# A change to a kernel

A Trainium2 kernel in Tile. Each change is traced through the code before it is run; then its result is given, and at the end why.

## The inputs

From the reference program:

~~~python
D_MODEL = 1024
BATCH = 1
SEQ = 256
DEPTH = 2
HEAD_DIM = 64
A_HEADS = 4
A_KEY_DIM = 64
A_VAL_DIM = 64
A_CHUNK = 16
B_CHANNELS = 256
B_KERNEL = 31
C_HEADS = 4
C_PATTERNS = ((128, 1), (512, 4), (2048, 16))
C_BLOCK = 64
D_HEADS = 4
D_KV_HEADS = 2
D_HALF_WINDOW = 128
ROPE_THETA = 500000.0
ROPE_DIM = HEAD_DIM // 4
FFN_DIM = 2816
N_EXPERTS = 8
TOP_K = 2
EXPERT_DIM = 3584
MOE_BLOCK = 128
A_WIDTH = A_HEADS * A_VAL_DIM
B_WIDTH = B_CHANNELS
C_WIDTH = C_HEADS * HEAD_DIM
D_WIDTH = D_HEADS * HEAD_DIM
MIX_WIDTH = A_WIDTH + B_WIDTH + C_WIDTH + D_WIDTH
IN_SIZES = (A_HEADS * A_KEY_DIM, A_HEADS * A_KEY_DIM, A_HEADS * A_KEY_DIM, A_WIDTH, A_WIDTH,
            B_CHANNELS, B_CHANNELS,
            C_WIDTH, C_WIDTH, C_WIDTH,
            D_WIDTH, D_KV_HEADS * HEAD_DIM, D_KV_HEADS * HEAD_DIM)
IN_WIDTH = sum(IN_SIZES)
DEEPNORM_ALPHA = (2 * DEPTH) ** 0.25
DEEPNORM_BETA = (8 * DEPTH) ** -0.25
LN_EPS = 1e-5
RMS_EPS = 1e-6
NEG_INF = -1e30
def setup_inputs(seed: int = 0) -> dict:
    key = jax.random.key(seed)
    ks = jax.random.split(key, 24)
    nrm = lambda k, shape, scale: jax.random.normal(k, shape, jnp.float32) * scale
    n_dense = (DEPTH + 1) // 2
    n_moe = DEPTH // 2
    return {
        "x": nrm(ks[0], (BATCH, SEQ, D_MODEL), 1.0),
        "c": nrm(ks[1], (BATCH, D_MODEL), 1.0),
        "positions": jnp.broadcast_to(jnp.arange(SEQ, dtype=jnp.int32), (BATCH, SEQ)),
        "w_ada": nrm(ks[2], (DEPTH, D_MODEL, 6 * D_MODEL), 0.1 * D_MODEL ** -0.5),
        "b_ada": nrm(ks[3], (DEPTH, 6 * D_MODEL), 0.01),
        "w_in": nrm(ks[4], (DEPTH, D_MODEL, IN_WIDTH), D_MODEL ** -0.5),
        "w_out": nrm(ks[5], (DEPTH, MIX_WIDTH, D_MODEL), DEEPNORM_BETA * MIX_WIDTH ** -0.5),
        "a_lower_bound": nrm(ks[6], (DEPTH, A_HEADS * A_KEY_DIM), 0.5),
        "a_norm_w": 1.0 + nrm(ks[7], (DEPTH, A_VAL_DIM), 0.02),
        "b_conv_w": nrm(ks[8], (DEPTH, B_KERNEL, B_CHANNELS), B_KERNEL ** -0.5),
        "b_conv_b": nrm(ks[9], (DEPTH, B_CHANNELS), 0.02),
        "b_norm_w": 1.0 + nrm(ks[10], (DEPTH, B_CHANNELS), 0.02),
        "b_norm_b": nrm(ks[11], (DEPTH, B_CHANNELS), 0.02),
        "d_sink": nrm(ks[12], (DEPTH, D_HEADS), 1.0),
        "ln_w": 1.0 + nrm(ks[13], (DEPTH, 2, D_MODEL), 0.02),
        "ln_b": nrm(ks[14], (DEPTH, 2, D_MODEL), 0.02),
        "ffn_w_up": nrm(ks[15], (n_dense, D_MODEL, 2 * FFN_DIM), D_MODEL ** -0.5),
        "ffn_w_down": nrm(ks[16], (n_dense, FFN_DIM, D_MODEL), DEEPNORM_BETA * FFN_DIM ** -0.5),
        "moe_router": nrm(ks[17], (n_moe, D_MODEL, N_EXPERTS), D_MODEL ** -0.5),
        "moe_w_up": nrm(ks[18], (n_moe, N_EXPERTS, D_MODEL, 2 * EXPERT_DIM), D_MODEL ** -0.5),
        "moe_w_down": nrm(ks[19], (n_moe, N_EXPERTS, EXPERT_DIM, D_MODEL), DEEPNORM_BETA * EXPERT_DIM ** -0.5),
    }
def setup_inputs(seed=0):
    import zlib
    import numpy as np
    out = dict(_drawn_inputs(seed))
    spreads = {}
    factors = {'b_ada': 3.317,
     'a_lower_bound': 4.691,
     'a_norm_w': 23.037,
     'b_conv_b': 4.759,
     'b_norm_w': 23.973,
     'b_norm_b': 8.0,
     'd_sink': 70.593}
    for name, (base, spread) in spreads.items():
        noise = np.random.default_rng([zlib.crc32(name.encode()), seed]).standard_normal(out[name].shape)
        drawn = base * np.exp(spread * noise) if base else spread * noise
        out[name] = __import__('jax').numpy.asarray(drawn.astype(out[name].dtype))
    for name, factor in factors.items():
        out[name] = (out[name] * factor).astype(out[name].dtype)
    return out
~~~

## The kernel

This version passes the check below. Parts that the changes do not touch are left out, as marked.

~~~python
import math
from contextlib import ExitStack
import numpy as np
import concourse.bass as bass
from concourse import mybir
F32 = mybir.dt.float32
F32R = mybir.dt.float32r
I32 = mybir.dt.int32
U32 = mybir.dt.uint32
U8 = mybir.dt.uint8
AF = mybir.ActivationFunctionType
ALU = mybir.AluOpType
AX = mybir.AxisListType
P = 128
S = 256
NB = S // P
D = 1024
KD = D // P
DEPTH = 2
NH = 4
HD = 64
CONV = 31
PAD = CONV // 2
ROPE = 16
HR = ROPE // 2
THETA = 500000.0
FFN = 2816
NE = 8
EDIM = 3584
FB = 256
NFB = FFN // FB
NEB = EDIM // FB
ALPHA = (2 * DEPTH) ** 0.25
LN_EPS = 1e-5
RMS_EPS = 1e-6
NEG = -1e30
RING = 10
RAW = 4
AHEAD = 1
PAIRS = 5
PROJ = (1, 0)
MIX = (6, 3)
FEED = (2, 2, 2, 3, 3, 3, 3, 3, 3, 3, 0)
PACKED = 4 * P + HR
SMALL = 5 * P + HR + HD
LEVELS = (1, 2, 4, 8, 16, 32)
def shape_constants():
    t = np.arange(S)
    d = np.abs(t[:, None] - t[None, :])
    mult = (d <= 64).astype(np.int64) + (t[:, None] % 4 == t[None, :] % 4) + (t[:, None] % 16 == t[None, :] % 16)
    with np.errstate(divide="ignore"):
        bias_c = np.where(mult > 0, 8.0 * np.log(np.maximum(mult, 1)), 8.0 * NEG).astype(np.float32)
    bias_d = np.where(d <= 128, 0.0, 8.0 * NEG).astype(np.float32)
    bias = np.stack([bias_c, bias_d]).reshape(2, NB, P, S).transpose(2, 0, 1, 3)
    s, u = np.meshgrid(np.arange(P), np.arange(P), indexing="ij")
    masks = []
    for h in LEVELS:
        same = (s // (2 * h)) == (u // (2 * h))
        masks.append(same & (s // h % 2 != u // h % 2))
    masks.append(s == u)
    masks = np.stack(masks, axis=1).astype(np.float32)
    inv = (np.float64(THETA) ** (-np.arange(HR) * (2.0 / ROPE))).astype(np.float32)
    small = np.zeros((P, SMALL), np.float32)
    small[:, 0:P] = np.eye(P)
    small[:, P:2 * P] = s < u
    small[:, 2 * P:3 * P] = 1.0
# ... lines 67 to 71 left out
    return {
        "k_bias": np.ascontiguousarray(bias),
        "k_masks": np.ascontiguousarray(masks),
        "k_small": small,
    }
def lay_out(i):
# ... lines 78 to 81 left out
    o["pos"] = n["positions"].reshape(NB, P).T
    o["w_ada"] = n["w_ada"].reshape(DEPTH, D, 6, KD, P).transpose(0, 2, 3, 4, 1).reshape(DEPTH, 6, KD // 2, 2, P, D).transpose(0, 1, 2, 4, 3, 5)
    o["b_ada_c"] = n["b_ada"].reshape(DEPTH, 6, KD, P).transpose(3, 0, 1, 2)
    cols = np.arange(3072)
    aq, aff, afb, ai, ag, bv, bg, cq, ck, cv = [cols[256 * j:256 * j + 256] for j in range(10)]
# ... lines 87 to 90 left out
    o["w_in"] = n["w_in"][:, :, order].reshape(DEPTH, 2, 4, P, 6, 512).transpose(0, 4, 1, 3, 2, 5)
    o["w_out"] = n["w_out"].reshape(DEPTH, 4, 2, P, D).transpose(0, 1, 3, 2, 4)
    lb = n["a_lower_bound"].reshape(DEPTH, NH, HD).transpose(2, 0, 1)
    o["lb"] = np.concatenate([lb, lb], axis=0)
    o["a_norm_w"] = n["a_norm_w"]
    cw = n["b_conv_w"].reshape(DEPTH, CONV, 2, P).transpose(3, 0, 2, 1)
    cb = [n[k].reshape(DEPTH, 2, P).transpose(2, 0, 1)[..., None] for k in ("b_conv_b", "b_norm_w", "b_norm_b")]
    o["conv"] = np.concatenate([cw] + cb, axis=3)
    o["sink"] = n["d_sink"].reshape(1, DEPTH * NH)
    ln = np.stack([n["ln_w"], n["ln_b"]], axis=2)
    o["ln"] = ln.reshape(DEPTH, 2, 2, D)
    o["ln_c"] = ln.reshape(DEPTH, 2, 2, KD, P).transpose(4, 0, 1, 2, 3)
    def up(w, nb):
        lead = w.shape[:-2]
        w = w.reshape(*lead, 2, 4, P, 2, nb, FB)
        k = len(lead)
        return w.transpose(*range(k), k + 4, k, k + 2, k + 1, k + 3, k + 5)
    o["f_up"] = up(n["ffn_w_up"][0], NFB)
    o["f_dn"] = n["ffn_w_down"][0].reshape(NFB, 2, P, D).transpose(0, 2, 1, 3)
    o["router"] = n["moe_router"][0].reshape(KD, P, NE).transpose(1, 0, 2)
    o["m_up"] = up(n["moe_w_up"][0], NEB)
    o["m_dn"] = n["moe_w_down"][0].reshape(NE, NEB, 2, P, D).transpose(0, 1, 3, 2, 4)
    o.update(shape_constants())
    return {k: np.ascontiguousarray(v) for k, v in o.items()}
OUTS = {"out": ((S, D), F32)}
def trunk(tc, a, dbg=None):
    nc = tc.nc
    ctx = ExitStack()
    V, A, T, G = nc.vector, nc.scalar, nc.tensor, nc.gpsimd
    const = ctx.enter_context(tc.tile_pool(name="const", bufs=1))
    base = ctx.enter_context(tc.tile_pool(name="base", bufs=1))
    sml = ctx.enter_context(tc.tile_pool(name="sml", bufs=2))
    psm = ctx.enter_context(tc.tile_pool(name="psm", bufs=1, space=bass.MemoryType.PSUM))
    psa = ctx.enter_context(tc.tile_pool(name="psa", bufs=2, space=bass.MemoryType.PSUM))
    def show(name, ap):
        if dbg is not None and name in dbg:
            nc.gpsimd.dma_start(a[name], ap)
    def bank(tag):
        return psm.tile([P, 512], F32, name=tag, bufs=count[tag])
    def acc2():
        return psa.tile([P, 2, 512], F32, name="acc")
    mix = ExitStack()
    work = mix.enter_context(tc.tile_pool(name="mix", bufs=1))
    count = {"pa": 2, "pb": 1, "pc": 1, "wp": 4, "hT": 4, "qS": 2, "FL": 2, "qk": 2, "qT": 2, "att": 2, "attT": 2,
             "aff": 2}
    def s4(name, tag, dt=F32):
        return work.tile([P, 1024], dt, name=name, tag=tag, bufs=count.get(tag, 1))
    def s2(name, tag):
        return work.tile([P, 512], F32, name=name, tag=tag, bufs=count.get(tag, 1))
    def s1(name, dt=F32):
        return base.tile([P, 256], dt, name=name, tag="k1", bufs=8)
    lo_, hi_ = slice(0, HD), slice(HD, P)
    sc = work.tile([P, D], F32, name="sc")
    nc.scalar.dma_start(sc, a["c"].to_broadcast([P, D]))
    small = const.tile([P, SMALL], F32, name="small")
    nc.scalar.dma_start(small, a["k_small"])
    ident, tri, ones = small[:, 0:P], small[:, P:2 * P], small[:, 2 * P:3 * P]
    slots, inv = small[:, 3 * P:4 * P], small[:, 4 * P:4 * P + HR]
    fold, place = small[:, PACKED:PACKED + HD], small[:, PACKED + HD:PACKED + HD + P]
    bac = const.tile([P, DEPTH, 6, KD], F32, name="bac")
    nc.scalar.dma_start(bac, a["b_ada_c"])
    x = const.tile([P, NB, D], F32, name="x")
    nc.scalar.dma_start(x, a["x"].rearrange("(b p) d -> p b d", p=P))
    lnc = const.tile([P, DEPTH, 2, 2, KD], F32, name="lnc")
    lbr = work.tile([P, DEPTH, NH], F32, name="lbr")
    mraw = s4("mraw", "FL")[:, 0:(len(LEVELS) + 1) * P].rearrange("p (m t) -> p m t", t=P)
    conv = work.tile([P, DEPTH, 2, CONV + 3], F32, name="conv")
    anw = work.tile([P, DEPTH, HD], F32, name="anw")
    pos = work.tile([P, NB], I32, name="pos")
    bias = work.tile([P, 2, NB, S], F32, name="bias")
    sink = const.tile([P, DEPTH * NH], F32, name="sink")
    rtr = const.tile([P, KD, NE], F32, name="rtr")
    def later_loads():
        for t, src in ((lnc, a["ln_c"]), (lbr, a["lb"]), (mraw, a["k_masks"]), (conv, a["conv"]), (pos, a["pos"]), (bias, a["k_bias"]),
                       (sink, a["sink"].to_broadcast([P, DEPTH * NH])), (rtr, a["router"])):
            nc.sync.dma_start(t, src)
        for l in range(DEPTH):
            nc.sync.dma_start(anw[:, l], a["a_norm_w"][l:l + 1, :].to_broadcast([P, HD]))
        V.tensor_copy(masks, mraw)
    def raw(name):
        return base.tile([P, 2048], F32, name=name, tag="raw", bufs=RAW)
    def split_w(src, name):
        w = raw(name)
        nc.sync.dma_start(w, src)
        return halves(w, name)
    def halves(w, name, at=None):
        out = []
        for j in range(2):
            wj = w[:, 1024 * j:1024 * j + 1024]
            if at is not None:
                pair = pairs[(2 * at + j) % PAIRS]
            else:
                pair = work.tile([P, 2, 1024], F32R, name=f"{name}{j}", tag="wp", bufs=count["wp"])
            split(pair[:, 0], pair[:, 1], wj)
            out.append((pair[:, 0], pair[:, 1]))
        return out
    def mm3(ps, xh, xl, wh, wl, first, last):
        T.matmul(ps, xh, wh, start=first, stop=False)
        T.matmul(ps, xh, wl, start=False, stop=False)
        T.matmul(ps, xl, wh, start=False, stop=last)
    def split(h, lo, src):
        A.copy(h, src)
        V.tensor_sub(lo, src, h.bitcast(F32))
    def rsqrt(v, eps, n):
        tile_ = lambda nm: s1(nm) if n == S else sml.tile([P, n], F32, name=nm, tag=f"{nm}{n}")
        ve, y, q = tile_("rs_v"), tile_("rs_y"), tile_("rs_q")
        V.tensor_scalar(ve, v, eps, None, op0=ALU.add)
        V.tensor_scalar(y.bitcast(U32), ve.bitcast(U32), 1, None, op0=ALU.logical_shift_right)
        V.tensor_scalar(y.bitcast(I32), y.bitcast(I32), -1.0, float(0x5F3759DF), op0=ALU.mult, op1=ALU.add)
        for _ in range(3):
            if n == 1:
                V.scalar_tensor_tensor(q, y, y[:, 0:1], ve, op0=ALU.mult, op1=ALU.mult)
            else:
                V.tensor_mul(q, y, y)
                V.tensor_mul(q, q, ve)
            V.tensor_scalar(q, q, -0.5, 1.5, op0=ALU.mult, op1=ALU.add)
            V.tensor_mul(y, y, q)
        return y
    def halves_T(name, tags=(("hT", "hT"), ("hT", "hT"))):
        return [[s4(f"{name}{q}{j}", tags[q][j], F32R).rearrange("p (k t) -> p k t", k=4) for j in range(2)] for q in range(2)]
    def affine(name, ps, q, cw, cb, n=P):
        t = s2(name, "aff")
        for j in range(4):
            k = 4 * q + j
            sl = slice(j * n, (j + 1) * n)
            if j % 2:
                A.activation(t[:, sl], ps[:, sl], AF.Identity, scale=cw[:, k:k + 1], bias=cb[:, k:k + 1])
            else:
                V.tensor_scalar(t[:, sl], ps[:, sl], cw[:, k:k + 1], cb[:, k:k + 1], op0=ALU.mult, op1=ALU.add)
        return t
    def transposed(src, b, q):
        ps = bank("pa")
        for j in range(4):
            k = 4 * q + j
            T.transpose(ps[:, j * P:(j + 1) * P], src[:, k * P:(k + 1) * P], ident)
        return ps
    def to_T(src, b, q, hT, cw, cb):
        t = affine("hTf", transposed(src, b, q), q, cw, cb)
        h, lo = [u[:, :, b * P:(b + 1) * P] for u in hT[q]]
        split(h, lo, t.rearrange("p (j t) -> p j t", j=4))
    A.activation(sc, sc, AF.Silu)
    mods = {}
    def ada_steps(todo):
        for l, piece in todo:
            c = mods[l, piece] = const.tile([P, KD], F32, name=f"mod{l}{piece}")
            for k in range(0, KD, 2):
                w = raw("wada")
                nc.sync.dma_start(w, a["w_ada"][l, piece, k // 2].rearrange("p j d -> p (j d)"))
                for i in range(2):
                    wi = w[:, D * i:D * i + D]
                    V.tensor_tensor_reduce(wi, wi, sc, 1.0, 0.0, ALU.mult, ALU.add, c[:, k + i:k + i + 1])
                if k == KD - 2:
                    V.scalar_tensor_tensor(c, c, float(piece in (1, 2, 4, 5)), bac[:, l, piece], op0=ALU.add, op1=ALU.add)
                yield
    ada = ada_steps([(0, 1), (0, 0), (0, 2), (0, 4), (0, 3), (0, 5), (1, 1), (1, 0), (1, 2), (1, 4), (1, 3), (1, 5)])
    def feed(n):
        for _ in range(n):
            next(ada, None)
    def gate_rows(l, piece, c):
        last = (l, piece) == (DEPTH - 1, 5)
        r = (base if last else work).tile([P, D], F32, name=f"gate{l}{piece}", tag="glast" if last else "gate", bufs=1)
        for h in range(2):
            diag = s2("gdiag", "aff")
            V.tensor_mul(diag.rearrange("p (k t) -> p k t", k=4), ident[:, None, :].to_broadcast([P, 4, P]),
                         c[:, 4 * h:4 * h + 4, None].to_broadcast([P, 4, P]))
            ps = bank("pc")
            T.matmul(ps, ones, diag, start=True, stop=True)
            A.copy(r[:, 512 * h:512 * h + 512], ps)
        return r
    def ln_cols(l, j, sc1, sh):
        cw, cb = [const.tile([P, KD], F32, name=f"{n}{l}{j}") for n in ("cw", "cb")]
        V.tensor_mul(cw, lnc[:, l, j, 0], sc1)
        V.tensor_mul(cb, lnc[:, l, j, 1], sc1)
        V.tensor_add(cb, cb, sh)
        return cw, cb
    def residual(b, y, g1):
        t = s4("ln_t", "qk")
        V.tensor_mul(t, y, g1)
        xb = x[:, b]
        V.scalar_tensor_tensor(xb, xb, ALPHA, t, op0=ALU.mult, op1=ALU.add)
        st = sml.tile([P, 2, 6], F32, name="bn_st")
        for q in range(2):
            V.bn_stats(st[:, q], xb[:, 512 * q:512 * q + 512])
        mv = sml.tile([P, 2], F32, name="bn_mv")
        V.bn_aggr(mv, st)
        return mv, rsqrt(mv[:, 1:2], LN_EPS, 1)
    def normalise(b, mv, r):
        xh = s4("ln_xh", "qT")
        V.tensor_scalar(xh, x[:, b], mv[:, 0:1], r, op0=ALU.subtract, op1=ALU.mult)
        return xh
    def norm_affine(l, j, xn):
        for q in range(2):
            n = slice(512 * q, 512 * q + 512)
            wb = []
            for r in range(2):
                t = base.tile([P, 512], F32, name="lnr", tag="lnr", bufs=2)
                nc.gpsimd.dma_start(t, a["ln"][l, j, r:r + 1, n].to_broadcast([P, 512]))
                wb.append(t)
            for b in range(NB):
                G.tensor_mul(x[:, b, n], xn[b][:, n], wb[0])
                G.tensor_add(x[:, b, n], x[:, b, n], wb[1])
    cos = work.tile([P, NB, HR], F32, name="cos")
    sin = work.tile([P, NB, HR], F32, name="sin")
    def rotary_tables():
        pf = sml.tile([P, NB], F32, name="posf")
        V.tensor_copy(pf, pos)
        an = sml.tile([P, NB, HR], F32, name="ang")
        for b in range(NB):
            V.tensor_scalar(an[:, b], inv, pf[:, b:b + 1], None, op0=ALU.mult)
        n_i = sml.tile([P, NB, HR], I32, name="n_i")
        n_f = sml.tile([P, NB, HR], F32, name="n_f")
        V.tensor_scalar(n_f, an, 1.0 / (2 * math.pi), None, op0=ALU.mult)
        V.tensor_copy(n_i, n_f)
        V.tensor_copy(n_f, n_i)
# ... lines 305 to 307 left out
        for c in (c1, c2, c3):
            V.scalar_tensor_tensor(an, n_f, -c, an, op0=ALU.mult, op1=ALU.add)
        lim = 3.1415925
        V.tensor_scalar(an, an, lim, -lim, op0=ALU.min, op1=ALU.max)
        A.activation(sin, an, AF.Sin)
        A.activation(an, an, AF.Abs)
        V.tensor_scalar(an, an, -1.0, math.pi / 2, op0=ALU.mult, op1=ALU.add)
        A.activation(cos, an, AF.Sin)
    lbt = const.tile([P, NH], F32, name="lbt")
    direction = const.tile([P, 2], F32, name="direction")
    for j, rows in enumerate((lo_, hi_)):
        V.memset(direction[rows, j:j + 1], 1.0)
        V.memset(direction[rows, 1 - j:2 - j], 0.0)
    omlb = const.tile([P, NH], F32, name="omlb")
    def lower_bounds():
        m = sml.tile([P, NH], F32, name="lb_m")
        V.tensor_max(m, lbr[:, 0], lbr[:, 1])
        e = sml.tile([P, DEPTH, NH], F32, name="lb_e")
        for l in range(DEPTH):
            V.tensor_sub(e[:, l], lbr[:, l], m)
        A.activation(e, e, AF.Exp)
        V.tensor_add(m, e[:, 0], e[:, 1])
        V.reciprocal(m, m)
        for l in range(DEPTH):
            V.tensor_mul(e[:, l], e[:, l], m)
        V.tensor_add(lbt, e[:, 0], e[:, 1])
        V.tensor_sub(lbt, lbt, e[:, 0])
        V.tensor_scalar(omlb, lbt, -1.0, 1.0, op0=ALU.mult, op1=ALU.add)
    masks = work.tile([P, len(LEVELS) + 1, P], U8, name="masks")
    cu = work.tile([P, 2, S + 2 * PAD], F32, name="cu")
    for e in (0, PAD + S):
        V.memset(cu[:, :, e:e + PAD], 0.0)
    def mixer(l, hT, meanwhile):
        def weights(chunk):
            for q in range(2):
                for j, w in enumerate(split_w(a["w_in"][l, chunk, q], "win")):
                    for i in range(2):
                        yield 4 * q + 2 * j + i, [t[:, 512 * i:512 * i + 512] for t in w]
            feed(PROJ[l])
        def tokens(chunk, out):
            ac = acc2()
            ps = [ac[:, b] for b in range(NB)]
            for k, (wh, wl) in weights(chunk):
                for b in range(NB):
                    tb = slice(b * P, (b + 1) * P)
                    mm3(ps[b], *[t[:, k % 4, tb] for t in hT[k // 4]], wh, wl, k == 0, k == KD - 1)
            for b in range(NB):
                out(b, ps[b])
        def channels(chunk):
            ac = [acc2() for _ in range(2)]
            ps = [ac[c // 2][:, c % 2, 0:S] for c in range(4)]
            for k, (wh, wl) in weights(chunk):
                xh, xl = [t[:, k % 4] for t in hT[k // 4]]
                for c in range(4):
                    cs = slice(c * P, (c + 1) * P)
                    T.matmul(ps[c], wh[:, cs], xh, start=k == 0, stop=False)
                    T.matmul(ps[c], wh[:, cs], xl, start=False, stop=False)
                    T.matmul(ps[c], wl[:, cs], xh, start=False, stop=k == KD - 1)
            return ps
        blocks = lambda t: t.rearrange("p (b n) -> p b n", b=NB)
        heads = lambda t: t.rearrange("p (h d) -> p h d", h=NH)
        pz = channels(0)
        meanwhile()
        gates = group_a_gates(l, pz)
        qt = s4("qt", "qS").rearrange("p (b h j d) -> p b h j d", b=NB, h=NH, j=2)
        vt = blocks(s2("vt", "vt"))
        def take_q(b, ps):
            for j in range(2):
                A.copy(qt[:, b, :, j], heads(ps[:, 0:256]))
            A.copy(vt[:, b], ps[:, 256:512])
        tokens(1, take_q)
        pb = channels(5)
        gb = s2("gb", "cs").rearrange("p (j t) -> p j t", j=2)
        for j in range(2):
            A.activation(gb[:, j], pb[2 + j], AF.Sigmoid)
            V.tensor_mul(cu[:, j, PAD:PAD + S], pb[j], gb[:, j])
        vc, gt = blocks(s2("vc", "vc")), blocks(s2("gt", "gt"))
        def take_g(b, ps):
            A.copy(vc[:, b], ps[:, 0:256])
            A.activation(gt[:, b], ps[:, 256:512], AF.Sigmoid)
            V.tensor_mul(gt[:, b], ps[:, 256:512], gt[:, b])
            V.tensor_mul(heads(gt[:, b]), heads(gt[:, b]), anw[:, l, None, :].to_broadcast([P, NH, HD]))
        tokens(4, take_g)
        qk = [blocks(s4(f"qk{j}", "qk")) for j in range(2)]
        for j in range(2):
            tokens(2 + j, lambda b, ps: A.copy(qk[j][:, b], ps))
        yT = halves_T(f"yT{l}", (("U", "W"), ("hT", "hT")))
        def put(k0, y):
            ps = bank("pa" if k0 == 0 else "pb").rearrange("p (j t) -> p j t", j=2)
            for j in range(2):
                for b in range(NB):
                    T.transpose(ps[:, j, b * P:(b + 1) * P], y[:, b, j * P:(j + 1) * P], ident)
            split(*[t[:, k0 % 4:k0 % 4 + 2] for t in yT[k0 // 4]], ps)
        cd, ga = group_cd(l, qk, vc, put), group_a(l, *gates, qt, vt, gt, put)
        gb = group_b(l, *[t[:, 2:4] for t in yT[0]])
        next(cd)
        for i, _ in enumerate(ga):
            if i >= 2:
                next(cd, None)
            if i >= 2:
                next(gb, None)
        feed(MIX[l])
        for g in (cd, gb):
            for _ in g:
                pass
        return yT
    def project_out(l, yT):
        accs = [acc2() for _ in range(NB)]
        tail = KD - 2
        def step(k, b, w):
            wh, wl = w
            tb = slice(b * P, (b + 1) * P)
            for h in range(2):
                n = slice(512 * h, 512 * h + 512)
                mm3(accs[b][:, h], *[t[:, k % 4, tb] for t in yT[k // 4]], wh[:, n], wl[:, n], k == 0, k == KD - 1)
        ws = []
        for k in range(KD):
            if k % 2 == 0:
                ws += split_w(a["w_out"][l, k // 2], "wout")
            if k < tail:
                for b in range(NB):
                    step(k, b, ws[k])
        for b in range(NB):
            for k in range(tail, KD):
                step(k, b, ws[k])
        return accs
    def group_a_gates(l, pz):
        F, U = s4("gF", "FL"), s4("gU", "U")
        hv = lambda t: t.rearrange("p (h t) -> p h t", h=NH)
        for h in range(NH):
            A.activation(hv(F)[:, h], pz[h], AF.Sigmoid)
            A.activation(hv(U)[:, h], pz[h], AF.Sigmoid, scale=-1.0)
            if l > 0:
                V.tensor_scalar(hv(F)[:, h], hv(F)[:, h], omlb[:, h:h + 1], lbt[:, h:h + 1], op0=ALU.mult, op1=ALU.add)
                V.tensor_scalar(hv(U)[:, h], hv(U)[:, h], omlb[:, h:h + 1], None, op0=ALU.mult)
        return F, U
    def group_a(l, F, U, qt, vt, gt, put):
        hv = lambda t: t.rearrange("p (h t) -> p h t", h=NH)
        W = s4("gW", "W")
        for b in range(NB):
            tb = slice(b * P, (b + 1) * P)
            ps = bank("pa")
            for h in range(NH):
                T.transpose(ps[:, h * P:(h + 1) * P], qt[:, b, h].rearrange("p j d -> p (j d)"), ident)
            A.activation(hv(W)[:, :, tb], hv(ps), AF.Sigmoid)
            V.tensor_mul(hv(W)[:, :, tb], hv(W)[:, :, tb], hv(ps))
        sc_ = [hv(s4(f"gS{b}", "qS")) for b in range(NB)]
        def products(b, left, right):
            tb = slice(b * P, (b + 1) * P)
            ps = bank("pa")
            for h in range(NH):
                T.matmul(ps[:, h * P:(h + 1) * P], hv(left)[:, h, tb], hv(right)[:, h, tb], start=True, stop=True)
            return hv(ps)
        def take(b, m, ps):
            if m is None:
                for rows, cols in ((lo_, hi_), (hi_, lo_)):
                    A.copy(sc_[b][rows, :, b * P + cols.start:b * P + cols.stop], ps[rows, :, cols])
            else:
                V.copy_predicated(sc_[b][:, :, b * P:(b + 1) * P], masks[:, m, None, :].to_broadcast([P, NH, P]), ps)
        def grow(t, Tt, n, left, right, b):
            v = t.rearrange("p (h b m j n) -> p h b m j n", h=NH, b=NB, j=2, n=n)[:, :, b]
            f = Tt.rearrange("p (h b m j) -> p h b m j", h=NH, b=NB, j=2)[:, :, b]
            for rows, j in ((left, 0), (right, 1)):
                V.tensor_mul(v[rows, :, :, j], v[rows, :, :, j],
                             f[rows, :, :, 1 - j, None].to_broadcast([HD, NH, P // (2 * n), n]))
        ps = [products(b, U, W) for b in range(NB)]
        for b in range(NB):
            take(b, len(LEVELS), ps[b])
        yield
        V.tensor_mul(W, W, F)
        Tt = F
        for i, n in enumerate(LEVELS + (64,)):
            blk = lambda t: t.rearrange("p (m j n) -> p m j n", j=2, n=n)
            L = s4("gL", "FL")
            for j in range(2):
                A.activation(blk(L)[:, :, j], blk(U)[:, :, j], AF.Copy, scale=direction[:, j:j + 1])
            ps = [products(b, L, W) for b in range(NB)]
            m = 1024 // (2 * n)
# ... lines 486 to 488 left out
            if n < 64:
                T2 = work.tile([P, 512 >> i % 2], F32, name=f"gT{i % 2}", bufs=1)[:, 0:m]
                V.tensor_mul(T2, tt[:, :, 0], tt[:, :, 1])
            for b in range(NB):
                grow(W, Tt, n, hi_, lo_, b)
                take(b, i if n < 64 else None, ps[b])
            if n < 64:
                Tt = T2
            yield
        for rows, sb, tb in ((lo_, 0, 1), (hi_, 1, 0)):
            ps = bank("pa")
            for h in range(NH):
                T.matmul(ps[:, h * P:(h + 1) * P], hv(U)[rows, h, sb * P:(sb + 1) * P],
                         hv(W)[rows, h, tb * P:(tb + 1) * P], start=True, stop=True)
            A.copy(sc_[sb][:, :, tb * P:(tb + 1) * P], hv(ps))
        ya = s2("ya", "ya").rearrange("p (b n) -> p b n", b=NB)
        for b in range(NB):
            ps = bank("pa")
            for h in range(NH):
                for sb in range(NB):
                    T.matmul(ps[:, h * HD:(h + 1) * HD], sc_[sb][:, h, b * P:(b + 1) * P],
                             vt[:, sb, h * HD:(h + 1) * HD], start=sb == 0, stop=sb == NB - 1)
            y = ya[:, b]
            A.activation(y, ps[:, 0:256], AF.Square)
            ss = sml.tile([P, NH], F32, name="gss")
            V.reduce_sum(ss, hv(y), axis=AX.X)
            V.tensor_scalar(ss, ss, 1.0 / HD, None, op0=ALU.mult)
            r = rsqrt(ss, RMS_EPS, NH)
            V.tensor_mul(y, ps[:, 0:256], gt[:, b])
            V.tensor_mul(hv(y), hv(y), r[:, :, None].to_broadcast([P, NH, HD]))
        show(f"d_ya{l}", ya)
        put(0, ya)
    def group_b(l, yh, yl):
        y = s2("cy", "cy").rearrange("p (j t) -> p j t", j=2)
        for j in range(2):
            wj = lambda t: conv[:, l, j, t:t + 1]
            V.tensor_scalar(y[:, j], cu[:, j, 0:S], wj(0), wj(CONV), op0=ALU.mult, op1=ALU.add)
            for t in range(1, CONV):
                V.scalar_tensor_tensor(y[:, j], cu[:, j, t:t + S], wj(t), y[:, j], op0=ALU.mult, op1=ALU.add)
                if t % 10 == 0:
                    yield
        yield
        ps = bank("pa").rearrange("p (b n) -> p b n", b=NB)
        yt = s2("csq", "cs").rearrange("p (b n) -> p b n", b=NB)
        for b in range(NB):
            for j in range(2):
                T.transpose(ps[:, b, j * P:(j + 1) * P], y[:, j, b * P:(b + 1) * P], ident)
        st, mv = sml.tile([P, NB, 6], F32, name="cb_st"), sml.tile([P, NB, 2], F32, name="cb_mv")
        for b in range(NB):
            V.bn_stats(st[:, b], ps[:, b])
            V.bn_aggr(mv[:, b], st[:, b])
        r = rsqrt(mv[:, :, 1], LN_EPS, NB)
        for b in range(NB):
            V.tensor_scalar(yt[:, b], ps[:, b], mv[:, b, 0:1], r[:, b:b + 1], op0=ALU.subtract, op1=ALU.mult)
        ps = bank("pa").rearrange("p (j t) -> p j t", j=2)
        for j in range(2):
            for b in range(NB):
                T.transpose(ps[:, j, b * P:(b + 1) * P], yt[:, b, j * P:(j + 1) * P], ident)
            A.activation(y[:, j], ps[:, j], AF.Silu, scale=conv[:, l, j, CONV + 1:CONV + 2], bias=conv[:, l, j, CONV + 2:CONV + 3])
        show(f"d_yb{l}", y)
        split(yh, yl, y)
    def group_cd(l, qk, vc, put):
        for q, nh in ((qk[0], 8), (qk[1], 6)):
            v = q[:, :, 0:nh * HD].rearrange("p b (h d) -> p b h d", h=nh)
            for b in range(NB):
                x1, x2 = v[:, b, :, 0:HR], v[:, b, :, HR:ROPE]
                cb, sb_ = [t[:, b, None, :].to_broadcast([P, nh, HR]) for t in (cos, sin)]
                t = [sml.tile([P, nh, HR], F32, name=f"ro{nh}{j}") for j in range(4)]
# ... lines 557 to 564 left out
        for g, nchunk in ((0, 4), (1, 3)):
            for c0 in range(0, nchunk, 2):
                ps = bank("pb").rearrange("p (c t) -> p c t", c=2)
                n = min(2, nchunk - c0)
                for c in range(n):
                    for b in range(NB):
                        T.transpose(ps[:, c, b * P:(b + 1) * P], qk[g][:, b, (c0 + c) * P:(c0 + c + 1) * P], ident)
                A.copy(qv[g][:, c0:c0 + n], ps[:, 0:n])
        yield
        heads = []
        for h in range(NH):
            heads.append((0, h // 2, 2 + h // 2, (lo_, hi_)[h % 2], lambda sb, h=h: vc[:, sb, h * HD:(h + 1) * HD]))
        for h in range(NH):
            kv = h // 2
            heads.append((1, h % 2, 2, (lo_, hi_)[kv],
                          lambda sb, kv=kv: qk[1][:, sb, 384 + kv * HD:384 + (kv + 1) * HD]))
        for g in range(2):
            y = s2("ycd", "ycd").rearrange("p (b n) -> p b n", b=NB)
            for b in range(NB):
                ls = sml.tile([P, NH], F32, name="ls")
# ... lines 585 to 587 left out
                for i, pair in enumerate(pairs):
                    hs = slice(pair[0], pair[1] + 1, pair[1] - pair[0])
                    ps = ac[:, i].rearrange("p (h t) -> p h t", h=2)
                    for j, h in enumerate(pair):
                        ti, qc, kc, rows, _ = heads[4 * g + h]
                        T.matmul(ps[:, j], qv[ti][rows, qc, b * P:(b + 1) * P], qv[ti][rows, kc, :], start=True, stop=True)
                    s = s2("att", "att").rearrange("p (h t) -> p h t", h=2)
                    mx, nm = [sml.tile([P, 2], F32, name=n) for n in ("mx", "nm")]
                    for j in range(2):
                        V.tensor_tensor_reduce(s[:, j], ps[:, j], bias[:, g, b], 0.125, -3e38, ALU.add, ALU.max, mx[:, j:j + 1])
                    if g == 1:
                        sk = sink[:, l * NH:(l + 1) * NH][:, hs]
                        V.tensor_max(mx, mx, sk)
                    V.tensor_scalar(nm, mx, -1.0, None, op0=ALU.mult)
                    for j, h in enumerate(pair):
                        A.activation(s[:, j], s[:, j], AF.Exp, bias=nm[:, j:j + 1], accum_out=ls[:, h:h + 1])
                    if g == 1:
                        es = sml.tile([P, 2], F32, name="es")
                        V.tensor_add(es, sk, nm)
                        A.activation(es, es, AF.Exp)
                        V.tensor_add(ls[:, hs], ls[:, hs], es)
                    pt = bank("pb")
                    for j in range(2):
                        for sb in range(NB):
                            T.transpose(pt[:, (2 * j + sb) * P:(2 * j + sb + 1) * P], s[:, j, sb * P:(sb + 1) * P], ident)
                    pT.append(s2("attT", "attT"))
                    A.copy(pT[i], pt)
                    yield
                po = bank("pb")
                for i, pair in enumerate(pairs):
                    for j, h in enumerate(pair):
                        for sb in range(NB):
                            T.matmul(po[:, h * HD:(h + 1) * HD], pT[i][:, (2 * j + sb) * P:(2 * j + sb + 1) * P],
                                     heads[4 * g + h][4](sb), start=sb == 0, stop=sb == NB - 1)
                V.reciprocal(ls, ls)
                V.tensor_mul(y[:, b].rearrange("p (h d) -> p h d", h=NH), po[:, 0:256].rearrange("p (h d) -> p h d", h=NH),
                             ls[:, :, None].to_broadcast([P, NH, HD]))
            show(f"d_y{'cd'[g]}{l}", y)
            put(4 + 2 * g, y)
    def glu_up(ws, *rows, into=None):
        ps = [bank("pa") for _ in rows]
        for i, w in enumerate(ws):
            for k in (2 * i, 2 * i + 1):
                wh, wl = [t[:, 512 * (k % 2):512 * (k % 2) + 512] for t in w]
                for p, x_ in zip(ps, rows):
                    mm3(p, *x_(k), wh, wl, k == 0, k == KD - 1)
        out = []
        for p in ps:
            g = s1("g_act")
            A.activation(g, p[:, 0:FB], AF.Silu)
            V.tensor_mul(g, g, p[:, FB:2 * FB])
            ps2 = bank("pb")
            for j in range(2):
                T.transpose(ps2[:, j * P:(j + 1) * P], g[:, j * P:(j + 1) * P], ident)
            gh, gl = into or [s1(n, F32R).rearrange("p (j t) -> p j t", j=2) for n in ("g_h", "g_l")]
            split(gh, gl, ps2[:, 0:FB].rearrange("p (j t) -> p j t", j=2))
            out.append((gh, gl))
        return out
    def glu_down(ac, g, wd, first, last):
        gh, gl = g
        for j in range(2):
            wh, wl = wd[j]
            for h in range(2):
                n = slice(512 * h, 512 * h + 512)
                mm3(ac[:, h], gh[:, j], gl[:, j], wh[:, n], wl[:, n], first and j == 0, last and j == 1)
    def up_weights(src):
        for q in range(2):
            yield from split_w(src[q], "wup")
    def ffn(hT):
        accs = [acc2() for _ in range(NB)]
        rows = [lambda k, tb=slice(b * P, (b + 1) * P): [t[:, k % 4, tb] for t in hT[k // 4]] for b in range(NB)]
        def downs(f, gs):
            wd = split_w(a["f_dn"][f], "fdn")
            for b in range(NB):
                glu_down(accs[b], gs[b], wd, f == 0, f == NFB - 1)
        prev = None
        for f in range(NFB):
# ... lines 665 to 667 left out
            prev = gs
            feed(FEED[f])
            if f == 5:
                mods["gate"] = gate_rows(0, 5, mods[0, 5])
        downs(NFB - 1, prev)
        return accs
    order = [(g, i) for f in range(NEB + 1) for g, i in ((f, 0), (f, 1), (f - 1, 2)) if 0 <= g < NEB]
    def fetch(n):
        e, (f, i) = n // len(order), order[n % len(order)]
        nc.sync.dma_start(ring[n % RING], a["m_up"][e, f, i] if i < 2 else a["m_dn"][e, f])
    ring, pairs = [], []
    def start_fetching():
        for i in range(RING):
            ring.append(raw("ring") if i < RAW else work.tile([P, 2048], F32, name="rawb", bufs=RING - RAW))
            fetch(i)
    def moe(xn, cw, cb, g2):
        lg = sml.tile([P, NB, NE], F32, name="lg")
        ind = const.tile([P, NB, NE], F32, name="ind")
        gate = const.tile([P, NB, NE], F32, name="gate")
        rank = const.tile([P, 2, NB, NE], F32, name="rank")
        for b in range(NB):
            hf = [affine("hTr", transposed(xn[b], b, q), q, cw, cb) for q in range(2)]
            ps = bank("pc")
            for k in range(KD):
                T.matmul(ps[:, 0:NE], hf[k // 4][:, (k % 4) * P:(k % 4 + 1) * P], rtr[:, k], start=k == 0, stop=k == KD - 1)
            V.tensor_copy(lg[:, b], ps[:, 0:NE])
            top = sml.tile([P, 8], F32, name="top")
            V.max(top, lg[:, b])
            ti = sml.tile([P, 8], U32, name="topi")
            V.max_index(ti, top, lg[:, b])
            tf = sml.tile([P, 8], F32, name="topf")
            V.tensor_copy(tf, ti)
            d = sml.tile([P, 2], F32, name="topd")
# ... lines 701 to 703 left out
            o2 = sml.tile([P, 2, NE], F32, name="oh2")
# ... lines 705 to 707 left out
            for j in range(2):
                V.tensor_scalar(o2[:, j], o2[:, j], d[:, j:j + 1], None, op0=ALU.mult)
            V.tensor_add(gate[:, b], o2[:, 0], o2[:, 1])
        show("d_lg", lg)
        ps = bank("pc")
        T.matmul(ps[:, 0:NE], tri, ind[:, 0], start=True, stop=True)
        T.matmul(ps[:, 8:16], ones, ind[:, 0], start=True, stop=False)
# ... lines 715 to 717 left out
        for r in range(2):
            V.tensor_scalar(rank[:, r], ps[:, 0:16].rearrange("p (b e) -> p b e", b=NB), float(-P * r), None, op0=ALU.add)
        cnt = const.tile([P, NE], I32, name="cnt")
        V.tensor_copy(cnt, ps[:, 16:24])
        counts = [nc.values_load(cnt[0:1, e:e + 1], min_val=0, max_val=S) for e in range(NE)]
        pairs.extend(work.tile([P, 2, 1024], F32R, name=f"pair{i}") for i in range(PAIRS))
        fa = [s4(f"facc{b}", f"facc{b}") for b in range(NB)]
        flag = const.tile([P, NE], F32, name="flag")
        V.tensor_scalar(flag, ps[:, 16:24], HD + 0.5, None, op0=ALU.is_lt)
        accs = [acc2() for _ in range(2)]
        xes = [work.tile([P, KD, P, 2], F32R, name=f"xe{i}") for i in range(2)]
        pTs = [work.tile([P, NB, P], F32, name=f"pT{i}") for i in range(2)]
        def gather(e, r, n, xe, pT, tag="pc"):
# ... lines 731 to 735 left out
            sel, wgt = [work.tile([P, NB, P], F32, name=nm) for nm in ("sel", "wgt")]
# ... lines 737 to 751 left out
        def scatter(ac, pT):
            y = s4("y_e", "qk")
            for q in range(2):
                A.copy(y[:, 512 * q:512 * q + 512], ac[:, q])
            for b in range(NB):
                for q in range(2):
                    n = slice(512 * q, 512 * q + 512)
                    ps = bank("pc")
                    T.matmul(ps, pT[:, b], y[:, n], start=True, stop=True)
                    V.tensor_add(fa[b][:, n], fa[b][:, n], ps)
        def meet(out, x, w, first, last):
            for i in range(2):
                T.matmul(out, x.rearrange("p t j -> p (t j)"), w[i], start=first and i == 0, stop=last and i == 1)
        def packed_up(n, ws, xe):
            ps = bank("pa")
            for k in range(KD):
# ... lines 768 to 779 left out
        def packed_down(n, ac, gp, wd, first, last):
            for j in range(2):
                for h in range(2):
                    meet(ac[:, h], gp[:, j], [w[:, 512 * h:512 * h + 512] for w in wd[j]], first and j == 0, last and j == 1)
        def full_up(n, ws, xe):
            return glu_up(ws, lambda k: (xe[:, k, :, 0], xe[:, k, :, 1]))[0]
        def part(e, f, i):
            n = e * len(order) + order.index((f, i))
            if n in ahead:
                return ahead[n]
            out = halves(ring[n % RING], "wup" if i < 2 else "mdn", n)
            if n + RING < NE * len(order):
                fetch(n + RING)
            return out
        def full_down(n, *rest):
            glu_down(*rest)
        def take_in():
            for b in range(NB):
                V.tensor_mul(fa[b], fa[b], g2)
                V.scalar_tensor_tensor(x[:, b], x[:, b], ALPHA, fa[b], op0=ALU.mult, op1=ALU.add)
        def prepare(e):
            gather(e, 0, P, xes[e % 2], pTs[e % 2], "pc" if e else "pa")
        def expert(e, main, over):
            parts = [(main, xes[e % 2], accs[e % 2])]
            def ups(f):
                ws = [w for i in range(2) for w in part(e, f, i)]
                return [(packed_up if n < P else full_up)(n, ws, xe) for n, xe, _ in parts]
            def downs(f, gs):
                wd = part(e, f, 2)
                for (n, _, ac), g in zip(parts, gs):
                    (packed_down if n < P else full_down)(n, ac, g, wd, f == 0, f == NEB - 1)
            if over:
                xo = work.tile([P, KD * P * 2], F32R, name="xo")[:, 0:KD * over * 2].rearrange("p (k t j) -> p k t j", k=KD, j=2)
                po = work.tile([P, NB, P], F32, name="pTo")
# ... lines 814 to 856 left out
        for b in range(NB):
            st = sml.tile([P, 2, 6], F32, name="bn_st")
# ... lines 859 to 864 left out
            mv = sml.tile([P, 2], F32, name="bn_mv")
# ... lines 866 to 875 left out
    for l in range(DEPTH):
# ... lines 877 to 880 left out
        def meanwhile():
            if l == 0:
                later_loads()
                lower_bounds()
                rotary_tables()
        yT = mixer(l, hT, meanwhile)
# ... lines 887 to 889 left out
        accs = project_out(l, yT)
# ... lines 891 to 899 left out
        else:
            st = [residual(b, ys[b], g1) for b in range(NB)]
            mix.close()
            work = ctx.enter_context(tc.tile_pool(name="moe", bufs=1))
# ... lines 904 to 918 left out
def kernel(**inputs):
# ... lines 920 to 924 left out
    aps = {k: nc.dram_tensor(k, v.shape, mybir.dt.from_np(v.dtype), kind="ExternalInput").ap() for k, v in arrays.items()}
    for k, (shape, dt) in OUTS.items():
        aps[k] = nc.dram_tensor(k, shape, dt, kind="ExternalOutput").ap()
# ... lines 928 to 932 left out
~~~

## The check

Each version is built for the chip and then run in the instruction-level simulator with its race detector on. The run must end, and the outputs must be finite and agree with the reference within bounds. A version can fail by a data race, a semaphore race, a deadlock, NaN or inf, wrong values, a read of memory that it has not written, or a refusal by the build. The simulator fills memory that was never written with NaN and refuses most reads of bytes that still belong to an earlier tile. Tile gives a tile its slot at its first write; tiles of one tag take their slots in the order in which the code first writes them, while other ready work may be reordered; a deadlock over slots is found when the kernel is built.

## Change 1, to the kernel above

~~~diff
--- before.py
+++ after.py
@@ -36,6 +36,8 @@
 NEG = -1e30
 RING = 10
 RAW = 4
+KS = (0, 1, 4, 5, 6, 7, 2, 3)
+TAIL = 4
 AHEAD = 1
 PAIRS = 5
 PROJ = (1, 0)
@@ -334,9 +336,12 @@
         V.tensor_sub(lbt, lbt, e[:, 0])
         V.tensor_scalar(omlb, lbt, -1.0, 1.0, op0=ALU.mult, op1=ALU.add)
     masks = work.tile([P, len(LEVELS) + 1, P], U8, name="masks")
-    cu = work.tile([P, 2, S + 2 * PAD], F32, name="cu")
+    cu = work.tile([P, S + 2 * PAD], F32, name="cu")
+    cup = work.tile([P, 2, S + 2 * PAD], F32R, name="cup")
     for e in (0, PAD + S):
-        V.memset(cu[:, :, e:e + PAD], 0.0)
+        V.memset(cu[:, e:e + PAD], 0.0)
+        for i in range(2):
+            A.activation(cup[:, i, e:e + PAD], ident[:, 0:PAD], AF.Copy, scale=0.0)
     def mixer(l, hT, meanwhile):
         def weights(chunk):
             for q in range(2):
@@ -380,7 +385,8 @@
         gb = s2("gb", "cs").rearrange("p (j t) -> p j t", j=2)
         for j in range(2):
             A.activation(gb[:, j], pb[2 + j], AF.Sigmoid)
-            V.tensor_mul(cu[:, j, PAD:PAD + S], pb[j], gb[:, j])
+            V.tensor_mul(gb[:, 1] if j else cu[:, PAD:PAD + S], pb[j], gb[:, j])
+        split(cup[:, 0, PAD:PAD + S], cup[:, 1, PAD:PAD + S], gb[:, 1])
         vc, gt = blocks(s2("vc", "vc")), blocks(s2("gt", "gt"))
         def take_g(b, ps):
             A.copy(vc[:, b], ps[:, 0:256])
@@ -404,31 +410,32 @@
         for i, _ in enumerate(ga):
             if i >= 2:
                 next(cd, None)
-            if i >= 2:
                 next(gb, None)
-        feed(MIX[l])
-        for g in (cd, gb):
+        for g in (gb, cd):
             for _ in g:
                 pass
+        feed(MIX[l])
         return yT
     def project_out(l, yT):
         accs = [acc2() for _ in range(NB)]
-        tail = KD - 2
+        def fetch_w(k, ws):
+            if k % 2 == 0:
+                ws[k], ws[k + 1] = split_w(a["w_out"][l, k // 2], "wout")
         def step(k, b, w):
             wh, wl = w
             tb = slice(b * P, (b + 1) * P)
             for h in range(2):
                 n = slice(512 * h, 512 * h + 512)
-                mm3(accs[b][:, h], *[t[:, k % 4, tb] for t in yT[k // 4]], wh[:, n], wl[:, n], k == 0, k == KD - 1)
-        ws = []
-        for k in range(KD):
-            if k % 2 == 0:
-                ws += split_w(a["w_out"][l, k // 2], "wout")
-            if k < tail:
-                for b in range(NB):
-                    step(k, b, ws[k])
+                mm3(accs[b][:, h], *[t[:, k % 4, tb] for t in yT[k // 4]], wh[:, n], wl[:, n], k == KS[0], k == KS[-1])
+        ws = {}
+        for k in KS[:-TAIL]:
+            fetch_w(k, ws)
+            for b in range(NB):
+                step(k, b, ws[k])
+        for k in KS[-TAIL:]:
+            fetch_w(k, ws)
         for b in range(NB):
-            for k in range(tail, KD):
+            for k in KS[-TAIL:]:
                 step(k, b, ws[k])
         return accs
     def group_a_gates(l, pz):
@@ -520,13 +527,23 @@
         put(0, ya)
     def group_b(l, yh, yl):
         y = s2("cy", "cy").rearrange("p (j t) -> p j t", j=2)
-        for j in range(2):
-            wj = lambda t: conv[:, l, j, t:t + 1]
-            V.tensor_scalar(y[:, j], cu[:, j, 0:S], wj(0), wj(CONV), op0=ALU.mult, op1=ALU.add)
-            for t in range(1, CONV):
-                V.scalar_tensor_tensor(y[:, j], cu[:, j, t:t + S], wj(t), y[:, j], op0=ALU.mult, op1=ALU.add)
-                if t % 10 == 0:
-                    yield
+        wj = lambda t: conv[:, l, 0, t:t + 1]
+        wp = work.tile([P, 2, CONV], F32R, name="conv_w")
+        split(wp[:, 0], wp[:, 1], conv[:, l, 1, 0:CONV])
+        ps = bank("pc")[:, 0:S]
+        for t in range(CONV):
+            dg = work.tile([P, 2, P], F32R, name="dg", bufs=3)
+            for i in range(2):
+                A.activation(dg[:, i], ident, AF.Copy, scale=wp[:, i, t:t + 1].bitcast(F32))
+            for i, k in ((0, 0), (0, 1), (1, 0)):
+                T.matmul(ps, dg[:, i], cup[:, k, t:t + S], start=t == i == k == 0, stop=t == CONV - 1 and i == 1)
+            if t == 0:
+                V.tensor_scalar(y[:, 0], cu[:, 0:S], wj(0), wj(CONV), op0=ALU.mult, op1=ALU.add)
+            else:
+                V.scalar_tensor_tensor(y[:, 0], cu[:, t:t + S], wj(t), y[:, 0], op0=ALU.mult, op1=ALU.add)
+            if t % 4 == 3:
+                yield
+        A.activation(y[:, 1], ps, AF.Identity, bias=conv[:, l, 1, CONV:CONV + 1])
         yield
         ps = bank("pa").rearrange("p (b n) -> p b n", b=NB)
         yt = s2("csq", "cs").rearrange("p (b n) -> p b n", b=NB)
~~~

### Trace

1. Hunks in order.
   - Constants `KS = (0, 1, 4, 5, 6, 7, 2, 3)` and `TAIL = 4`.
   - `cu` shrinks to [P, 286]. A new `cup` [P, 2, 286] F32R gets edge zeros written by ScalarE from `ident`.
   - `mixer`: the j=1 product goes into `gb[:, 1]` (tag "cs") and is split into `cup`.
   - `mixer` tail: `gb` drains before `cd`, and `feed(MIX[l])` moves behind both.
   - `project_out`: k runs in `KS` order with a tail of four, `ws` is a dict, and tag "wp" is used with its 4 slots.
   - `group_b`: channel half 1 is convolved on TensorE through bank "pc", with new tiles `conv_w` and `dg` (3 slots). Half 0 stays on VectorE.

2. Are the bytes of `cup` all written before the first read? `for e in (0, PAD + S)` gives e = 0 and 271, so columns 0..14 and 271..285 are zeroed for both i. The split writes 15..270 in both planes. The reads `cup[:, k, t:t + S]` run from 0..255 (t=0) through 15..270 (t=15) to 30..285 (t=30), all inside 286. The edge source `ident[:, 0:PAD]` is loaded by the DMA into `small` issued above it, and 0.0 times finite 0/1 values gives 0. In layer 1 only the middle is rewritten. Covered.

3. Is the j=1 product right? At j=0, `cu[:, 15:271]` = pb[0]·gb[:,0]. At j=1, sigmoid writes `gb[:, 1]`, and then `V.tensor_mul(gb[:, 1] ..., pb[j], gb[:, j])` works in place at identical addresses, elementwise, with one PSUM input. `split` then copies into the high plane on ScalarE and subtracts on VectorE, the same operand types as the weights' split. "cs" is later reused by `csq`, first written after the convolution in code order, and the split's reads of `gb` come before it. Nothing is lost.

4. Does the diagonal matmul compute the convolution? `dg[:, i]` = ident scaled by a per-partition scalar, so dg[p, c] = w[p] when p = c. With `lhsT` = dg, the output is ps[c, s] = w[c]·cup[c, t+s]. The pairs (0,0), (0,1), (1,0) are wh·ch, wh·cl, wl·ch, the same three terms as `mm3`. The weights are `conv[:, l, 1, 0:CONV]`, the taps of half 1. The bias is added by `AF.Identity, bias=conv[:, l, 1, CONV:CONV + 1]`, the column that `wj(CONV)` gives to half 0. The scale pointer is a [P, 1] view bitcast to F32 of `wp`, fully written by the split. Values agree.

5. Flags on bank "pc": `start=t == i == k == 0` chains to t==i, i==k, k==0, so it is true only for the first matmul. `stop` is true at t=30, i=1, which is the last. The Trainium skill's PSUM page says `first_mm` clears the whole 2 KiB bank on the quadrants written, so another start in the same bank during the 31 taps would spoil the sum. The other "pc" users printed are `gate_rows` and the moe code. `group_a` takes "pa", the printed `group_cd` takes "pb" plus an `ac`, and `put` takes "pa" or "pb". Some lines of `group_cd` and `group_a` are left out. With one slot in "pc", a later tile would also have to wait for the conv tile's release after `A.activation(y[:, 1], ps, ...)`. Interleaved transposes and products land in other banks.

6. Generator counts. `ga` yields once plus seven levels, i = 0..7. The `gb` yields fall at t = 3, 7, ..., 27 (seven) and one after, eight in all. Steps i = 2..7 take six, stopping at t=23. Then `group_a` ends with `put(0, ya)`, and the drain does t = 24..30, the norm and the final split. Could the early part write `yT[0]` while gU or gW (same tags "U", "W", one slot) is still in use? The split to `yh, yl` is the last statement of `group_b`, traced after the whole of `group_a`, whose last reads of U and W precede `put`. So the first write of `yT[0]` comes after their last readers.

7. Can the three `dg` slots cycle? Tap t+3 needs the matmuls of tap t, which need `cup`, the bank and `dg` of tap t, all traced earlier. At the first tap "pc" has not been held yet (layer 0) or was last held by an earlier, finished user (layer 1). Waits point only backwards. Layer 1's `conv_w` waits for layer 0's scale reads, also earlier.

8. Drain order: `gb` then `cd`. Their remaining PSUM tags are "pa" for `gb`, "pb" and acc for `cd`. Scratch of `rsqrt` with n=2 belongs to `gb`. `yT[1]` planes are written by `put(4)` and `put(6)` and do not depend on `gb`. `feed` only emits later loads and columns; its count is unchanged, and `mods` entries are produced before `mixer` returns. No order is broken.

9. `project_out`. `KS[:-TAIL]` = (0, 1, 4, 5) and the tail is (6, 7, 2, 3). `fetch_w` acts at 0, 4, 6, 2 and fills both k and k+1, so each `ws[k]` exists before its step. Source index k//2 is 0, 2, 3, 1. "wp" slots: 0, 1, 4, 5 fill four; 6, 7, 2, 3 need those released, and their steps for both b are already emitted. Four tail tiles live at once is exactly four slots, and no fifth is requested before the steps end. Each bank's first matmul is k=0 with start, the last is k=3 with stop, and the sum covers all eight k.

10. Space, since growth is real. `cu` goes 2304 to 1152 (padded), `cup` adds 2304, `conv_w` 256, `dg` 3·1024 = 3072: plus 4480 bytes. The printed mix-time tiles come to about const 13024, base 49152, `sml` 5952, and mix pool 136528 (largest: wp 32768, hT 16384, then FL, qS, qk, qT at 8192 each), 204656 in all. With growth that is about 209136, against about 208 KiB (about 212,800), which leaves about 3,700 bytes. Left-out lines could hold a few small tiles, so the total is not exact, but the printed ones fit. PSUM stays at pa 2 + pb 1 + pc 1 + acc 4 = 8 banks.

11. Operand legality. Moving operand `cup[:, k, t:t + S]` starts at 4·t bytes in its plane; the SBUF page of the Trainium skill requires a start at a multiple of element size, which holds for odd t. 256 output columns fill half a bank. Both matmul operands are F32R, written by ScalarE or VectorE in that dtype. The Trainium skill states no further F32R alignment rule. The ScalarE read of PSUM into `y[:, 1]` is allowed.

12. Weighing. Values, flags, slots and initialisation close. The riskiest new access is the shifted F32R read `cup[:, k, t:t + S]` into the long-open "pc" group; it is closed by the edge fills at e = 0 and 271, the split, and the single start. What remains is space of a few KiB and an unstated builder rule on odd F32R starts. The forecast is a pass.

Verdict before the run: it passes the check (chance of passing: 83 in 100).

### Result

The version passed the check.

## Why change 1 passed

A near version deadlocked:

~~~text
DeadlockException: Deadlock detected!
Tile lnr_2616 (needed by I-2617, InstDMACopy from kernel.py::289) is waiting for a slot of tag 'lnr' (without tag= or offset=, a tile's tag is its name) of pool 'base' (bufs=2); all of that tag's slots are held by lnr_2608, lnr_2610.
Tile gT0_1014 (needed by I-1015, InstTensorTensor from kernel.py::507) is waiting for a slot of tag 'gT0' (without tag= or offset=, a tile's tag is its name) of pool 'mix' (bufs=1); all of that tag's slots are held by gT0_908.
Tile gS1_879 (needed by I-891, InstCopyPredicated from kernel.py::482) is waiting for a slot of tag 'qS' of pool 'mix' (bufs=2); all of that tag's slots are held by gS0_878, qt_368.
[cut]
~~~

From that version to this one:

~~~diff
--- before.py
+++ after.py
@@ -411,18 +411,9 @@
             if i >= 2:
                 next(cd, None)
-            if i >= 2:
                 next(gb, None)
-        cd, ga = group_cd(l, qk, vc, put), group_a(l, *gates, qt, vt, gt, put)
-        gb = group_b(l, *[t[:, 2:4] for t in yT[0]])
-        next(cd)
-        for i, _ in enumerate(ga):
-            if i >= 3:
-                next(cd, None)
-            if i >= 2:
-                next(gb, None)
-        feed(MIX[l])
-        for g in (cd, gb):
+        for g in (gb, cd):
             for _ in g:
                 pass
+        feed(MIX[l])
         return yT
     def project_out(l, yT):
@@ -551,5 +542,5 @@
             else:
                 V.scalar_tensor_tensor(y[:, 0], cu[:, t:t + S], wj(t), y[:, 0], op0=ALU.mult, op1=ALU.add)
-            if t % 5 == 4:
+            if t % 4 == 3:
                 yield
         A.activation(y[:, 1], ps, AF.Identity, bias=conv[:, l, 1, CONV:CONV + 1])
~~~

The easiest place to break was the handover of tag "qS" in `group_a`. The count gives it two slots ("qS": 2) for three tiles: `qt`, gS0 and gS1. `qt` is read by `T.transpose(ps[...], qt[:, b, h]...)`, and both `sc_` tiles are first written later, by `take`. gS0 gets the free slot and gS1 gets `qt`'s slot, provided those transposes are `qt`'s last readers. In this version they are, because `group_a(l, *gates, qt, vt, gt, put)` is created once.

The near version's diff shows the line `cd, ga = group_cd(l, qk, vc, put), group_a(...)` a second time after the first loop. The second `group_a` reads the same `qt` again, later in code order. So `qt_368` stays held while the first pass wants gS1: "Tile gS1_879 ... waiting for a slot of tag 'qS' ... held by gS0_878, qt_368". The second read's transposes first write "pa" banks, which come in code order behind the first pass's "pa" banks, and those wait for the write of gS1, so the wait is circular. The message names tiles, tag and instruction. That the waits on gT0 and 'lnr' follow from it is likely; the message is cut. That a slot is given at first write, in code order within a tag, comes from the check's text; that it is freed only after the last access is inferred, and fits the message's "held by".

The new convolution and `KS` order also close: one `start`, and at most four "wp" tiles live.

The trace in hindsight. The forecast was right. Steps 5, 7 and 9 carried it for the new lines; step 10 counted the bytes of "qS", but no step looked at the handover of its slots, where the near run shows the single pass over `qt` to matter.

Step 8 is false in "remaining PSUM tags are "pa" for `gb`": by step 6 the drain still does t = 24..30, so "pc" is open too. The conclusion stands, since the printed `group_cd` lines use "pb" and an `ac`.

Step 10's total and step 5's bank ownership leaned on left-out lines. The result settles both open doubts of step 12 for the check: space sufficed and shifted F32R starts were accepted. Chip behaviour is not run.

To carry over. When a generator-driven block is moved or re-created, check that each tile sharing a tag with too few slots has its last reader before the next first write that needs its slot; a second pass over the same tile closes a cycle when its reads wait for work behind that write, as over `qt` here.
